# A change to a kernel

A Trainium2 kernel in raw Bass. Each change is traced through the code before it is run; then its result is given, and at the end why.

## The inputs

From the reference program:

~~~python
D_MODEL = 2048
BATCH = 1
SEQ = 256
DEPTH = 1
N_DIFF_HEADS = 8
DIFF_QK_DIM = 64
DIFF_V_DIM = 2 * DIFF_QK_DIM
N_DSA_HEADS = 8
DSA_HEAD_DIM = 128
N_IDX_HEADS = 16
IDX_DIM = 64
INDEX_TOPK = 256
D_FF = ((8 * D_MODEL // 3 + 255) // 256) * 256
ROPE_THETA = 500000.0
ROPE_FRACTION = 4
Q_BLOCK = 128
ADA_CHUNKS = 6
RMS_EPS = 1e-6
DIFF_Q = N_DIFF_HEADS * 2 * DIFF_QK_DIM
DIFF_K = N_DIFF_HEADS * 2 * DIFF_QK_DIM
DIFF_V = N_DIFF_HEADS * DIFF_V_DIM
DSA_Q = N_DSA_HEADS * DSA_HEAD_DIM
DSA_K = DSA_HEAD_DIM
DSA_V = DSA_HEAD_DIM
IDX_Q = N_IDX_HEADS * IDX_DIM
IDX_K = IDX_DIM
IDX_W = N_IDX_HEADS
PROJ_SIZES = (DIFF_Q, DIFF_K, DIFF_V, DSA_Q, DSA_K, DSA_V, IDX_Q, IDX_K, IDX_W)
PROJ_TOTAL = sum(PROJ_SIZES)
MIX_WIDTH = DIFF_V + N_DSA_HEADS * DSA_HEAD_DIM
GRID_W = 64
N_META = 16
EPS = 1e-6
NEG_INF = -1e30
NA_HEADS = 8
NA_HEAD_DIM = 128
NA_WIN_ROWS = 8
NA_WIN_COLS = 16
NA_COL_BLOCK = 16
NA_KEY_COLS = NA_COL_BLOCK + NA_WIN_COLS
MLA_HEADS = 8
MLA_Q_RANK = 512
def setup_inputs(seed=0):
    out = dict(first_inputs(seed))
    for name, value in second_inputs(seed + 1).items():
        if name != "x":
            out[name + "_2"] = value
    return out
def setup_inputs(seed=0):
    import zlib
    import numpy as np
    out = dict(_drawn_inputs(seed))
    spreads = {}
    factors = {'g_ffn_post': 3.429,
     'lambda_q1': 8.0,
     'na_q_g_2': 3.783,
     'na_k_g_2': 3.006,
     'na_meta_bias_2': 11.905,
     'mla_cq_g_2': 4.405,
     'mla_q_g_2': 4.319,
     'mla_k_g_2': 4.763,
     'conv_b_2': 30.433,
     'na_rpb_2': 5.655,
     'na_out_g_2': 2.758,
     'mla_out_g_2': 2.79,
     'ffn_norm_g_2': 4.083}
    for name, (base, spread) in spreads.items():
        noise = np.random.default_rng([zlib.crc32(name.encode()), seed]).standard_normal(out[name].shape)
        drawn = base * np.exp(spread * noise) if base else spread * noise
        out[name] = __import__('jax').numpy.asarray(drawn.astype(out[name].dtype))
    for name, factor in factors.items():
        out[name] = (out[name] * factor).astype(out[name].dtype)
    return out
~~~

## The kernel

This version passes the check below. Parts that the changes do not touch are left out, as marked.

~~~python
import math
from collections import deque
from contextlib import ExitStack
import numpy as np
import concourse.bass as bass
from concourse import mybir
P = 128
F32 = mybir.dt.float32
F32R = mybir.dt.float32r
I32 = mybir.dt.int32
ALU = mybir.AluOpType
ACT = mybir.ActivationFunctionType
# ... lines 13 to 110 left out
    def pe(self, fn, after=(), sig=None):
        return self.put("tensor", fn, after, sig, 1)
    def act(self, fn, after=(), sig=None):
        return self.put("scalar", fn, after, sig, 1)
    def dve(self, fn, after=(), sig=None):
        return self.put("vector", fn, after, sig, 1)
    def pool(self, fn, after=(), sig=None):
        return self.put("gpsimd", fn, after, sig, 1)
    def dma(self, out, src, after=(), sig=None):
# ... lines 120 to 139 left out
    def __init__(self, w, kts, cols, tiles, moving, n, evac, before=None, native=False, later=None, gap=2):
        self.w, self.kts, self.cols, self.tiles = w, kts, cols, tiles
        self.moving, self.n, self.evac, self.before = moving, n, evac, before
# ... lines 143 to 148 left out
def build(nc, io, out_dram):
    with ExitStack() as ctx:
# ... lines 151 to 162 left out
        def alias(name, off, shape, dt=F32):
# ... lines 164 to 207 left out
        free = [[] for _ in range(8)]
# ... lines 209 to 216 left out
        def mul(o, a, b, after=(), sig="dve_seq"):
            return dve(lambda e: e.tensor_tensor(o, a, b, ALU.mult), after, sig)
        def add(o, a, b, after=(), sig="dve_seq"):
            return dve(lambda e: e.tensor_tensor(o, a, b, ALU.add), after, sig)
        def sub(o, a, b, after=(), sig="dve_seq"):
            return dve(lambda e: e.tensor_tensor(o, a, b, ALU.subtract), after, sig)
        def vcopy(o, a, after=(), sig="dve_seq"):
            return dve(lambda e: e.tensor_copy(o, a), after, sig)
        def zero(o, after=(), sig="dve_seq"):
# ... lines 226 to 230 left out
        def stt(o, a, s, op0, b, op1, after=(), sig="dve_seq"):
            return dve(lambda e: e.scalar_tensor_tensor(out=o, in0=a, scalar=s, in1=b, op0=op0, op1=op1), after, sig)
        def add_max(o, a, b, mx, after=(), sig="dve_seq"):
            return dve(lambda e: e.tensor_tensor_reduce(out=o, in0=a, in1=b, scale=1.0, scalar=TAKEN, op0=ALU.add,
                                                        op1=ALU.max, accum_out=mx), after, sig)
        def recip(o, a, after=(), sig="dve_seq"):
            return dve(lambda e: e.reciprocal(o, a), after, sig)
        def acopy(o, a, after=(), sig="act_seq", scale=1.0):
            return act(lambda e: e.activation(o, a, ACT.Copy, scale=scale), after, sig)
        def afn(o, a, f, after=(), sig="act_seq", **kw):
            return act(lambda e: e.activation(o, a, f, **kw), after, sig)
        def mm(o, l, r, start=True, stop=True, after=(), sig=None, shared=False):
            return pe(lambda e: e.matmul(o, l, r, start=start, stop=stop, skip_group_check=shared), after, sig)
        def tr(o, a, k=P, after=(), sig=None):
            return pe(lambda e: e.transpose(o, a, con0[0:k, 0:k]), after, sig)
        bias_dram = nc.dram_tensor("na_bias", (8, 2, P, T), F32, kind="Internal").ap()
        plan = []
        at = {"dma": 0, "conv": 0, "ada": 0, "mm": 0, "slot": 0}
        ring, hi_ring = [], []
        los, adas = deque(), deque()
        user, taken = [None] * len(slot_off), [0] * len(slot_off)
        def take(slots, release):
            slot = min(slots, key=lambda s: taken[s])
            at["slot"] += 1
            taken[slot] = at["slot"]
            before, user[slot] = user[slot], release
            return slot, before
        def place(c, release):
            c["slot"], c["free"] = take(ring, release)
            c["release"] = release
            if c["kind"] == "mm" and not c["group"].native:
                c["hi"], c["hi_free"] = take(hi_ring, release)
            plan.append(c)
        def feed_dma(c):
            for src, o, w, k in c["src"]:
                c["land"] = dma(raw[c["slot"]][:, 0:k, o:o + w], src, [c["free"]], f"land{c['slot']}")
        def feed_conv(c):
            if c["kind"] == "ada":
                adas.extend((c, kk) for kk in range(c["k"]))
                return
            if c["group"].native:
                c["ready"] = c["land"]
                return
            k, w = c["k"], c["width"]
            r, h = raw[c["slot"]][:, 0:k, 0:w], whi[c["hi"]][:, 0:k, 0:w]
            t = acopy(h, r, [c["land"], c["hi_free"]], "w_hi")
            los.append((c, wlo[c["slot"]][:, 0:k, 0:w], r, h, t))
        def feed_adas(n):
            for _ in range(min(n, len(adas))):
                run_ada(*adas.popleft())
        def feed_los():
            while los:
                c, lo, r, h, t = los.popleft()
                c["ready"] = sub(lo, r, h.bitcast(F32), [t], "w_lo")
        def feed_dmas(end):
            while at["dma"] < min(len(plan), end):
                feed_dma(plan[at["dma"]])
                at["dma"] += 1
        def feed(n):
            feed_los()
            feed_adas(len(adas))
            feed_dmas(n + len(slot_off))
            while at["conv"] < len(plan) and at["conv"] <= n + 2 * AHEAD:
                if sum(c["kind"] == "mm" for c in plan[n + 1:at["conv"] + 1]) > AHEAD:
                    break
                feed_conv(plan[at["conv"]])
                at["conv"] += 1
        def plan_mm(group, i):
            kts = group.kts[i * CHUNK_K:(i + 1) * CHUNK_K]
            k = len(kts)
            at["mm"] += 1
            src, o = [], 0
            for lo, hi in group.cols:
                src.append((group.w[:, kts[0]:kts[0] + k, lo:hi], o, hi - lo, k))
                o += hi - lo
            place({"kind": "mm", "group": group, "kts": kts, "k": k, "src": src, "width": o, "first": i == 0,
                   "last": (i + 1) * CHUNK_K >= len(group.kts)}, ("mm_chunk", at["mm"]))
        def chunks_of(group):
            return (len(group.kts) + CHUNK_K - 1) // CHUNK_K
        def plan_group(group, between=None):
            for i in range(chunks_of(group)):
                plan_mm(group, i)
                if between:
                    between()
        def tiled(w):
            return w.rearrange("(k p) n -> p k n", p=P)
        w_ada = tiled(io["w_ada"])
        def plan_ada(g, i):
            at["ada"] += 1
            place({"kind": "ada", "g": g, "k0": i * CHUNK_K, "k": CHUNK_K,
# ... lines 321 to 327 stand in the diff
        m_banks, m_busy, m_given = [M_BANK, T_BANK], [False] * 8, [-9] * 8
        evac_due = [False] * 8
        def spawn(gen, lane=None):
            if lane is None:
                lane = turn[0] % 2
                turn[0] += 1
            lanes[lane].append(gen(lane))
        def lane_step(ln):
            if not lanes[ln]:
                return False
            try:
                return next(lanes[ln][0]) != "wait"
            except StopIteration:
                lanes[ln].popleft()
                return True
        def unit(keys, gen):
            waiting.append((keys, gen))
        def pipe_step(gap):
            step["now"] += 1
            moved = bool(active)
            for g in list(active):
                if next(g, "end") == "end":
                    active.remove(g)
            if waiting and step["now"] - step["last"] >= gap and all(k in tok for k in waiting[0][0]):
                g = waiting.popleft()[1](step["units"])
                step["units"] += 1
                step["last"] = step["now"]
                moved = True
                if next(g, "end") != "end":
                    active.append(g)
# ... lines 358 to 364 stand in the diff
                assert pump(), "side tasks wait for one another"
        def need(*keys):
            while any(k not in tok for k in keys):
                yield "wait"
        def wait_for(*keys):
            while any(k not in tok for k in keys):
                assert pump(), keys
        def take_m():
            yield
            while True:
                for b in m_banks:
                    if not m_busy[b] and not evac_due[b] and step["quarter"] - m_given[b] >= 2:
                        m_busy[b] = True
                        return b
                yield "wait"
        def pipe_banks():
            m_banks[:] = [M_BANK]
            while m_busy[S_BANK] or m_busy[T_BANK]:
                yield
        def give_m(b, *after):
            free[b] = list(after)
            m_busy[b] = False
            m_given[b] = step["quarter"]
        def side(quarter, gap):
            step["quarter"] += 1
            if quarter == 2:
                feed_los()
            feed_adas(ADAS[quarter - 1])
            if quarter % 2:
# ... lines 394 to 401 stand in the diff
                if g.before:
                    g.before()
                while any(evac_due[bank] for bank, _, _ in g.tiles):
                    assert pump(), "an evacuation waits"
            order = [(kk, i) for kk in range(c["k"]) for i in range(len(g.tiles))]
            if c["last"]:
                order.sort(key=lambda o: (o[1], o[0]))
            bank_done, freed = {}, {}
            quarter = 0
            for j, (kk, i) in enumerate(order):
                while 4 * j >= (quarter + 1) * len(order):
                    quarter += 1
                    side(quarter, g.gap)
                bank, off, at_col = g.tiles[i]
                first = c["first"] and kk == 0
                last = c["last"] and kk == c["k"] - 1
                o = ps[bank][:, at_col:at_col + g.n]
                start = first and at_col == 0
                sig = "mm_chunk" if j == len(order) - 1 else ("bank_done" if last else None)
                moving = g.moving(c["kts"][kk])
                hold = [c["ready"]] + (free[bank] if first else []) + moving[-1]
                if g.native:
                    t = mm(o, raw[c["slot"]][:, kk, off:off + P], moving[0], start, last, hold, sig, True)
                else:
                    h = whi[c["hi"]][:, kk, off:off + P]
                    mm(o, h, moving[0], start, False, hold, None, True)
                    mm(o, h, moving[1], False, False, (), None, True)
                    t = mm(o, wlo[c["slot"]][:, kk, off:off + P], moving[0], False, last, (), sig, True)
                if last:
                    bank_done[bank] = t
            if c["last"]:
                for i, (bank, off, at_col) in enumerate(g.tiles):
                    if g.later:
                        evac_due[bank] = True
                        unit(g.later, lambda u, i=i, bank=bank, g=g: g.evac(i, ps[bank], bank_done[bank], bank))
                    else:
                        freed.setdefault(bank, []).extend(g.evac(i, ps[bank][:, at_col:at_col + g.n], bank_done[bank]))
                free_banks(freed)
            side(4, g.gap)
        def free_banks(freed):
            for bank in freed:
                free[bank] = freed[bank]
        def evacuated(bank, *after):
            free[bank] = list(after)
            evac_due[bank] = False
        acc_free, acc_last = [None, None], [[None, None], [None, None]]
        def acc_of(g):
            return g // 4 if g < 8 else g % 2
        acc_due = [False, False]
        late_sums = []
        def run_ada(c, kk):
            g, k = c["g"], c["k0"] + kk
            while k == 0 and acc_due[acc_of(g)]:
                assert pump(), "a sum waits"
            a = acc[acc_of(g)][k % 2][:, :]
            w = raw[c["slot"]][:, kk, :]
            sig = "ada_chunk" if kk == c["k"] - 1 else "dve_seq"
            if k < 2:
                t = ts(a, w, csil[:, k:k + 1], ALU.mult, after=[c["land"], t_csil, acc_free[acc_of(g)]], sig=sig)
            else:
                t = stt(a, w, csil[:, k:k + 1], ALU.mult, a, ALU.add, [c["land"], acc_last[acc_of(g)][k % 2]], sig)
            acc_last[acc_of(g)][k % 2] = t
            if k == KD - 1:
                a, b = acc[acc_of(g)]
                t = add(a[:, :], a[:, :], b[:, :], acc_last[acc_of(g)], "ada_acc")
                acc_due[acc_of(g)] = True
                (late_sums if g >= 20 else lanes[2]).append(column_sums(g, t))
        def column_sums(g, t):
            mb = yield from take_m()
            for j in range(4):
                t1 = mm(ps[mb][:, j * P:(j + 1) * P], acc[acc_of(g)][0][:, j * P:(j + 1) * P], ones, True, True,
                        [t, t_con0] + free[mb], "ada_sum", shared=True)
            acc_free[acc_of(g)], acc_due[acc_of(g)] = t1, False
            yield
            tok["mod", g] = add(mod[:, 4 * g:4 * g + 4], ps[mb][:, :].rearrange("p (j c) -> p j c", j=4)[:, :, 0],
                                vn("b_ada", 4 * g, 4), [t1, t_vec], "mod")
            give_m(mb, tok["mod", g])
            if 4 <= g < 8:
                yield from ada_first(g - 4)
        def run(a, b):
            for n in range(a, b):
                if plan[n]["kind"] == "mm":
                    feed(n)
                    run_mm(plan[n])
# ... lines 486 to 492 stand in the diff
            if addend is None:
                tv = ts(v, total, 1.0 / n, ALU.mult, EPS, ALU.add, after, "rs_v")
            else:
                tv = stt(v, total, 1.0 / n, ALU.mult, addend, ALU.add, after, "rs_v")
            if m is not None:
                give_m(m, tv)
            if read:
                read(tv)
            tl = afn(r, v, ACT.Ln, [tv])
            te = afn(r, r, ACT.Exp, [tl], "rs_e", scale=-0.5)
            yield
            a = mul(t, r, r, [te])
            b = stt(t, t, -0.5, ALU.mult, v, ALU.mult, [a])
            return stt(dst, t, 1.5, ALU.add, r, ALU.mult, [b], sig)
        def t3(w):
            return [tmp[:, j, 0:w] for j in range(3)]
        def sum_squares(src_of, ready_of, count, width, step, dst, n, key, also=()):
            def gen(lane):
                while evac_due[O_BANK]:
                    yield "wait"
                ring = [tok.get(("sqr", i)) for i in range(4)]
                made = {}
                lag = min(step, 2)
                for j in range(count + lag):
                    if j < count:
                        yield from need(*ready_of(j))
                        made[j] = afn(SQR[:, j % 4, 0:width], src_of(j), ACT.Square,
                                      [tok[r] for r in ready_of(j)] + [ring[j % 4]], "sq")
                    k = j - lag
                    if k >= 0:
                        ring[k % 4] = mm(ps[O_BANK][:, 0:width], ones, SQR[:, k % 4, 0:width], k == 0, k == count - 1,
                                         [made[k]] + (free[O_BANK] if k == 0 else []), "sq_sum")
                        tok["sqr", k % 4] = ring[k % 4]
                    if j % step == step - 1 and k < count - 1:
                        yield
                yield from need(*also)
                def read(tv):
                    free[O_BANK] = [tv]
                tok[key] = yield from rsqrt_steps(dst, ps[O_BANK][:, 0:width], n, t3(width),
                                                  [ring[(count - 1) % 4]] + [tok[a] for a in also], read=read)
            return gen
        def ln_exp():
            act(lambda e: e.preload_act_table_set("natural_log_exp_and_others"))
        t_con1 = ("ld_con1", 16)
        t_vec = dma(vec[:, :], io["vecs"], [], "ld_vec")
        t_con0 = dma(con0[:, :], io["con0"], [], "ld_con0")
        R1 = Region(p_off)
        posi = alias("posi", p_off, [P, T], I32)
        OD = alias("OD", p_off, [P, 2, 8, P])
        IQ = R1.new("IQ", [P, 8, T])
        B2H = alias("B2H", R1.off, [P, 8, T], F32R)
        DQ = R1.new("DQ", [P, 8, T])
        B2L = alias("B2L", R1.off, [P, 8, T], F32R)
        DK = R1.new("DK", [P, 8, T])
        DV = R1.new("DV", [P, 2, 8, P])
        SQ = R1.new("SQ", [P, 8, T])
        SK = R1.new("SK", [P, T])
        SV = R1.new("SV", [P, 2, P])
        MI = R1.new("MI", [P, T])
        IKZ = R1.new("IKZ", [P, 2, T])
        SELB = R1.new("SELB", [P, 2, T])
        H = alias("H", R1.off, [P, KD, T])
        BH = R1.new("BH", [P, 8, T], F32R)
        BL = R1.new("BL", [P, 8, T], F32R)
        VRAW = R1.new("VRAW", [P, 4, T])
        sc_a = R1.new("sc_a", [P, T])
        sc_b = R1.new("sc_b", [P, T])
        assert R1.off <= slot_off[SLOTS]
        r = Region(side_off)
        ws = r.new("ws", [P, 2, T])
        we = r.new("we", [P, 2, T])
        kz = [r.new(f"kz{i}", [P, 2, T]) for i in range(2)]
        wa = [r.new(f"wa{i}", [P, T]) for i in range(2)]
        pT = [r.new(f"pT{i}", [P, 2, P]) for i in range(2)]
        wq = r.new("wq", [P, P])
        wt = [[r.new(f"wt{i}{j}", [P, T]) for j in range(2)] for i in range(2)]
        assert r.off <= side_off + SIDE
        t_pos = dma(posi[:, :], io["positions"].partition_broadcast(P), [], "ld_pos")
        t_csil = afn(csil[:, :], vn("c", 0, 16), ACT.Silu, [t_vec], "csil")
        t_kz = [pool(lambda e, i=i: e.memset(kz[i][:, :, :], 0.0), [], "kz_clear") for i in range(2)]
# ... lines 573 to 633 left out
        def evac_rope(tile_of, rot, cos, sin, key, base):
            def evac(i, acc_, done):
                j = base + i
                t = acopy(tile_of(j), acc_[:, 0:T], [done], "proj")
                spawn(rope(tile_of(j), c1(rot), cos, sin, (key, j), t))
# ... lines 639 to 651 left out
        def evac_v(base):
            def evac(i, acc_, done):
                wait_for(("dv", i) if base else "sv")
                t = acopy(VRAW[:, i, :], acc_[:, 0:T], [done, tok.get(("vraw", i))], "proj")
                spawn(to_tokens(VRAW[:, i, :], DV[:, :, base + i, :], ("dv", base + i), t, i))
                return [t]
            return evac
        def evac_misc(i, acc_, done):
            dst = [MI[:, :], SK[:, :], VRAW[:, 0, :]][i]
            t = acopy(dst, acc_[:, 0:T], [done], "proj")
            if i == 0:
                tok["mi"] = t
                spawn(index_keys, 0)
            elif i == 1:
                spawn(rope(dst, c1("rot128"), cos128, sin128, "sk", t), 1)
            else:
                spawn(to_tokens(dst, SV[:, :, :], "sv", t, 0), 1)
# ... lines 669 to 732 left out
                tok["selb", qt] = add(SELB[:, qt, qt * P:nk], SELB[:, qt, qt * P:nk], c1("tri"), [t], "selb")
                yield
        def st(u, i, n=1):
            return small[:, 64 + 16 * (u % 2) + i:64 + 16 * (u % 2) + i + n]
        def transposed(u, a, t, n):
            for k in range(n):
                t1 = tr(ps[T_BANK][:, k * P:(k + 1) * P], a[:, k * P:(k + 1) * P], after=[t] + free[T_BANK], sig="transposed")
            tok["wa", u % 2] = t1
            yield
            t1 = acopy(pT[u % 2][:, 0:n, :], ps[T_BANK][:, 0:n * P].rearrange("p (k d) -> p k d", d=P),
                       [t1, tok.get(("pT", u % 2))], "pT_copy")
            free[T_BANK] = [t1]
            yield
            return t1
        def diff_unit(h, qt):
            def gen(u):
                yield from pipe_banks()
                nk = (qt + 1) * P
                bank = S_BANKS[u % 2]
                if qt == 0:
                    for i in range(2):
                        r = slice(64 * i, 64 * i + 64)
                        tok["kz", h] = acopy(kz[h % 2][r, i, :], DK[r, h, :], [tok["dk", h], t_kz[h % 2], tok.get(("kzf", h % 2))], "kz")
                yield
                yield
                s2 = ps[bank][:, 0:2 * nk].rearrange("p (i k) -> p i k", i=2)
                t = mm(s2, DQ[:, h, qt * P:(qt + 1) * P], kz[h % 2][:, :, 0:nk],
                       after=[tok["dq", h], tok["kz", h]] + free[bank], sig="scores")
                tok["kzf", h % 2] = t
                yield
                mask = con1[:, CON1["tri"] - qt * P:CON1["tri"] + P]
                mx, nm, sm, rc, rl = st(u, 0, 2), st(u, 2, 2), st(u, 4, 2), st(u, 6, 2), st(u, 8)
                e2 = we[:, :, 0:nk]
                for i in range(2):
                    t1 = add_max(ws[:, i, 0:nk], s2[:, i, :], mask, mx[:, i:i + 1], [t, t_con1, tok.get("ws")])
                free[bank] = [t1]
                t1 = ts(nm, mx, -0.125, ALU.mult, after=[t1], sig="row_max")
                yield
                for i in range(2):
                    tok["ws"] = t2 = afn(e2[:, i, :], ws[:, i, 0:nk], ACT.Exp, [t1, tok.get("we")], "exps",
                                         bias=nm[:, i:i + 1], scale=0.125, accum_out=sm[:, i:i + 1])
                yield
                t = recip(rc, sm, [t2])
                t3_ = mul(rl, rc[:, 1:2], nlam, [t, tok["nlam"]])
                a = wa[u % 2][:, 0:nk]
                t = ts(a, e2[:, 0, :], rc[:, 0:1], ALU.mult, after=[t, tok.get(("wa", u % 2))])
                tok["we"] = t = stt(a, e2[:, 1, :], rl, ALU.mult, a, ALU.add, [t, t3_], "probs")
                yield
                yield
                t1 = yield from transposed(u, a, t, qt + 1)
                o = ps[O_BANK][:, 0:P]
                for k in range(qt + 1):
                    t2 = mm(o, pT[u % 2][:, k, :], DV[:, k, h, :], k == 0, k == qt, [t1, tok["dv", h]] + free[O_BANK], "weighed")
                tok["pT", u % 2] = t2
                yield
                t3_ = acopy(OD[:, qt, h, :], o, [t2, tok["selb", 1]], "diff_od")
                tok["od", h, qt] = afn(wq[:, :], o, ACT.Square, [t2], "diff_od", accum_out=small[:, 96 + 8 * qt + h:97 + 8 * qt + h])
                free[O_BANK] = [tok["od", h, qt]]
            return gen
        def diff_out(h0):
            def gen(lane):
                hs = range(h0, h0 + 4)
                yield from need(*[("od", h, qt) for h in hs for qt in range(2)])
                def v(o):
                    return small[:, o:o + 16].rearrange("p (t h) -> p t h", t=2)[:, :, h0:h0 + 4]
                t = yield from rsqrt_steps(v(160), v(96), P, [v(112), v(128), v(144)],
                                           [tok["od", h, qt] for h in hs for qt in range(2)])
                for h in hs:
                    for qt in range(2):
                        i = 160 + 8 * qt + h
                        t1 = acopy(OD[:, qt, h, :], OD[:, qt, h, :], [t], "diff_on", scale=small[:, i:i + 1])
                    mb = yield from take_m()
                    for qt in range(2):
                        t2 = tr(ps[mb][:, qt * P:(qt + 1) * P], OD[:, qt, h, :], after=[t1] + free[mb], sig="transposed")
                    t2 = acopy(BH[:, h, :], ps[mb][:, 0:T], [t2, tok["gd"]], "bd_hi", scale=gd)
                    yield
                    tok["bd", h] = stt(BL[:, h, :], ps[mb][:, 0:T], gd, ALU.mult, BH[:, h, :].bitcast(F32), ALU.subtract,
                                       [t2], "bd_lo")
                    give_m(mb, tok["bd", h])
            return gen
        DSA_SCALE = float(P) ** -0.5
        def dsa_unit(h, qt):
            def gen(u):
                nk = (qt + 1) * P
                bank = S_BANKS[u % 2]
                s = ps[bank][:, 0:nk]
                t = mm(s, SQ[:, h, qt * P:(qt + 1) * P], SK[:, 0:nk], after=[tok["sq", h], tok["sk"]] + free[bank], sig="scores")
                yield
                mx, nm, sm, rc = st(u, 0), st(u, 1), st(u, 2), st(u, 3)
                t1 = add_max(ws[:, 0, 0:nk], s, SELB[:, qt, 0:nk], mx, [t, tok["selb", qt], tok.get("ws")])
                free[bank] = [t1]
                t1 = ts(nm, mx, -DSA_SCALE, ALU.mult, after=[t1], sig="row_max")
                yield
                tok["ws"] = t2 = afn(we[:, 0, 0:nk], ws[:, 0, 0:nk], ACT.Exp, [t1, tok.get("we")], "exps", bias=nm,
                                     scale=DSA_SCALE, accum_out=sm)
                yield
                t = recip(rc, sm, [t2])
                a = wa[u % 2][:, 0:nk]
                tok["we"] = t = ts(a, we[:, 0, 0:nk], rc, ALU.mult, after=[t, tok.get(("wa", u % 2))], sig="probs")
                yield
                yield
                t1 = yield from transposed(u, a, t, qt + 1)
                o = ps[O_BANK][:, 0:P]
                for k in range(qt + 1):
                    t2 = mm(o, SV[:, k, :], pT[u % 2][:, k, :], k == 0, k == qt, [t1, tok["sv"]] + free[O_BANK], "weighed")
                tok["pT", u % 2] = t2
                hi, lo = B2H[:, h, qt * P:(qt + 1) * P], B2L[:, h, qt * P:(qt + 1) * P]
                t3_ = acopy(hi, o, [t2], "b2_hi")
                yield
                tok["b2", h, qt] = sub(lo, o, hi.bitcast(F32), [t3_], "b2_lo")
                free[O_BANK] = [tok["b2", h, qt]]
            return gen
        w_in = tiled(io["w_in"])
        all_k = list(range(KD))
        full = [(b, P * b, 0) for b in range(4)]
        turn3 = [0]
        def two_banks():
            a = turn3[0]
            turn3[0] += 2
            return [((a + b // 2) % 3, P * b, T * (b % 2)) for b in range(4)]
        def from_h(k):
            wait_for(("h", k))
            return AH[:, k, 0:T], AL[:, k, 0:T], [tok["h", k]]
        def from_h32(k):
            wait_for(("h32", k))
            return H[:, k, :], [tok["h32", k]]
        def iq_of(j):
            return IQ[:, j, :]
        g_iq0 = Group(w_in, all_k, [(4352, 4864)], two_banks(), from_h32, T, evac_rope(iq_of, "rot64", cos64, sin64, "iq", 0), native=True)
        g_misc = Group(w_in, all_k, [(5328, 5456), (4096, 4352)], [(3, 0, 0), (4, 128, 0), (4, 256, T)], from_h32, T, evac_misc, native=True)
        def w_in_group(c0, evac, native=False):
            return Group(w_in, all_k, [(c0, c0 + 512)], two_banks(), from_h32 if native else from_h, T, evac, native=native)
        g_iq1 = w_in_group(4864, evac_rope(iq_of, "rot64", cos64, sin64, "iq", 4), True)
        def dq_group(i):
            return w_in_group(512 * i, evac_rope(lambda j: DQ[:, j, :], "rot64", cos64, sin64, "dq", 4 * i), i == 0)
        def dk_group(i):
            return w_in_group(1024 + 512 * i, evac_rope(lambda j: DK[:, j, :], "rot64", cos64, sin64, "dk", 4 * i), i == 0)
        def sq_group(i):
            return w_in_group(3072 + 512 * i, evac_rope(lambda j: SQ[:, j, :], "rot128", cos128, sin128, "sq", 4 * i))
        def hook(group, fn):
            inner = group.before
            def before():
                if inner:
                    inner()
                fn()
            group.before = before
            return group
        END0, END1, IN_SQR = range(SLOTS, SLOTS + 3)
        ring[:] = [*range(SLOTS), END0]
        for g in range(4):
            for i in range(2 * KD // CHUNK_K):
                plan_ada(g + 4 * (i // 8), i % 8)
                if g and i in (4, 6, 8, 10):
                    plan_mm([g_misc, g_iq0][i % 4 // 2], 2 * (g - 1) + (i > 6))
        for i in range(4):
            plan_mm([g_misc, g_iq0][i % 2], 6 + i // 2)
        stage_b = len(plan)
        ring[:] = [*range(SLOTS), END0, IN_SQR]
        rest_ada = [(g, i) for g in range(8, 20) for i in range(KD // CHUNK_K)]
        def one_ada():
            if rest_ada:
                plan_ada(*rest_ada.pop(0))
        plan_group(g_iq1, one_ada)
        late = [dq_group(0), dk_group(0), w_in_group(2048, evac_v(0)), dq_group(1), dk_group(1), w_in_group(2560, evac_v(4)),
                sq_group(0), sq_group(1)]
        hook(late[0], lambda: spawn(index_scores, 0))
        for h in range(8):
            for qt in range(2):
                unit([("dq", h), ("dk", h), ("dv", h), ("selb", 1)], diff_unit(h, qt))
# ... lines 902 to 909 stand in the diff
            plan_group(g, one_ada)
        w_o = tiled(io["w_o"])
        def from_b(k):
            if k < 8:
                wait_for(("bd", k))
                return BH[:, k, :], BL[:, k, :], [tok["bd", k]]
            wait_for(("b2", k - 8, 0), ("b2", k - 8, 1))
            return B2H[:, k - 8, :], B2L[:, k - 8, :], [tok["b2", k - 8, 0], tok["b2", k - 8, 1]]
        def evac_o1(c):
            def evac(i, acc_, done):
                tok["mix1", 4 * c + i] = acopy(MIX[:, 4 * c + i, 0:T], acc_[:, 0:T], [done], "mix1")
                return [tok["mix1", 4 * c + i]]
            return evac
        def evac_o2(c):
            def evac(i, acc_, done):
                n = 4 * c + i
                tok["mix", n] = add(MIX[:, n, 0:T], acc_[:, 0:T], MIX[:, n, 0:T], [done, tok["mix1", n]], "mix")
                return [tok["mix", n]]
            return evac
        def start_o2():
            spawn(sum_squares(lambda k: MIX[:, k, 0:T], lambda k: [("mix", k)], KD, T, 2, rsA[:, 0:T], D, "r_mix"), 1)
        for half in range(2):
            ring[:] = [*range(5), END0] + ([] if half else [IN_SQR])
            for c in range(4):
                g = Group(w_o, list(range(8 * half, 8 * half + 8)), [(512 * c, 512 * c + 512)], two_banks(), from_b, T,
                          [evac_o1, evac_o2][half](c), start_o2 if half and c == 0 else None)
                plan_group(g, one_ada)
        while rest_ada:
            one_ada()
        user[END1] = plan[-1]["release"]
        ring[:] = [*range(5), END0, END1]
        R2 = Region(p_off)
        CH = R2.new("CH", [P, 24, T], F32R)
        CL = R2.new("CL", [P, 24, T], F32R)
        FFB = R2.new("FFB", [P, KD, T])
        assert R2.off <= slot_off[SLOTS + 1]
        r = Region(side_off)
        FU = r.new("FU", [P, 1, T])
        FA = r.new("FA", [P, 2, T])
        G = r.new("G", [P, 4, 260])
        SG = r.new("SG", [P, 4, T])
        CV = r.new("CV", [P, 2, T])
        MT = r.new("MT", [P, KD, NM])
        assert r.off <= side_off + SIDE
        def start_ffn1():
            wait_for("r_mix", *[("mod", g) for g in range(8, 20)])
            spawn(x1_tiles, 0)
            spawn(sum_squares(lambda k: X[:, k, 0:T], lambda k: [("x1", k)], KD, T, 1, rsB[:, 0:T], D, "rs1"), 1)
        def residual_tiles(Y, width, rs, ga, gs, name, key, after):
            t2 = None
            for k in range(KD + 1):
                if k < KD:
                    y = Y[:, k, 0:width]
                    t = mul(y, y, rs[:, 0:width], after)
                if k:
                    j = k - 1
                    tok[key, j] = stt(AL[:, j, 0:T], X[:, j, 0:T], gs[:, j:j + 1], ALU.mult, AH[:, j, 0:T].bitcast(F32),
                                      ALU.subtract, [t2], "m_lo")
                if k < KD:
                    tok[name, k] = stt(X[:, k, 0:T], y, ga[:, k:k + 1], ALU.mult, X[:, k, 0:T], ALU.add, [t], name)
                    t2 = acopy(AH[:, k, 0:T], X[:, k, 0:T], [tok[name, k]], "m_hi", scale=gs[:, k:k + 1])
                    yield
        def x1_tiles(lane):
            ga, gsf = fold[:, 16:32], fold[:, 32:48]
            ta = mul(ga, mod[:, 32:48], vn("g_attn_post", 0, 16), [tok["mod", g] for g in range(8, 20)])
            tg = stt(gsf, mod[:, 64:80], 1.0, ALU.add, vn("g_ffn_pre", 0, 16), ALU.mult)
            for j in (T, T + 1):
                t = acopy(AH[:, :, j], mod[:, 48:64], [tok["mod", 15]], "m_hi")
                sub(AL[:, :, j], mod[:, 48:64], AH[:, :, j].bitcast(F32), [t], "m_lo")
            yield from residual_tiles(MIX, T, rsA, ga, gsf, "x1", "m1", [tok["r_mix"], ta, tg])
            tok["ld_meta"] = dma(MT[:, :, :], io["metaT"], [], "ld_meta")
            tok["ld_mb"] = dma(MB[:, :, :], io["na_meta_bias"].partition_broadcast(P), [], "ld_mb")
            tok["con2"] = dma(con2[:, :], io["con2"], [tok["x1", KD - 1]], "ld_con2")
            expand_bias()
        def from_m1(k):
            wait_for(("m1", k))
            return AH[:, k, 0:NQ2], AL[:, k, 0:NQ2], [tok["m1", k]]
        def sc(i):
            return small[:, 176 + i:177 + i]
        def gate_unit1(i, acc_, done, bank):
# ... lines 990 to 1059 left out
        def gate_sums():
            lanes[2].extend(late_sums)
            late_sums.clear()
        def ffn1_down2():
            gate_sums()
            ln_exp()
            spawn(meta_tokens, 1)
            spawn(sum_squares(lambda k: FFB[:, k, :], lambda k: [("ff", k)], KD, T, 2, rsA[:, 0:T], D, "r_ff", ["rs2m"]), 1)
# ... lines 1068 to 1109 left out
        def start_b2():
# ... lines 1111 to 1118 left out
            spawn(x2_tiles, 0)
            spawn(sum_squares(lambda k: X[:, k, 0:T], lambda k: [("x2", k)], KD, T, 1, rsB[:, 0:T], D, "rs2"), 1)
# ... lines 1121 to 1132 left out
        def evac_ckv(i, acc_, done):
            wait_for("rs2")
            if i == 2:
                tok["kpe"] = mul(KR[:, :], acc_[:, 0:L], rsB[:, :], [done, tok["rs2"], tok["x2", KD - 1]], "kpe")
                spawn(pe_keys, 1)
# ... lines 1138 to 1142 left out
            if i == 1:
                spawn(sum_squares(lambda k: CK[:, k, :], lambda k: [("ck32", k)], 2, L, 2, RCK[:, :], 256, "rck", ["con2"]), 0)
            return [tok["ck32", i]]
        def evac_cq(i, acc_, done):
# ... lines 1147 to 1150 left out
            if i == 3:
                spawn(sum_squares(lambda k: CQ[:, k, :], lambda k: [("cq32", k)], 4, NQ2, 2, rsA[:, 0:NQ2], 512, "rcq"), 0)
# ... lines 1153 to 1177 left out
        def evac_qup(c):
            def evac(i, acc_, done):
# ... lines 1180 to 1183 left out
                if c == 2:
                    spawn(mla_q(i), 0)
                return [tok[key]]
            return evac
        def evac_kvup(c):
            def evac(i, acc_, done):
                wait_for("rck")
                h = 4 * (c % 2) + i
                if c < 2:
                    wait_for("rcq")
                    tok["kn32", h] = mul(KN[:, h, :], acc_[:, 0:L], RCK[:, :], [done, tok["rck"]], "kvup")
                    spawn(mla_k(h), 2)
                    if h == 7:
                        spawn(out_norm(rsA[:, 0:NQ2], "r_mla", [("bm", hh, 1) for hh in range(8)], SSA), 2)
# ... lines 1198 to 1200 left out
                spawn(tokens2(o, VB, h, ("vb", h), t, h), 1)
# ... lines 1202 to 1359 left out
        def evac_ka(c):
            def evac(i, acc_, done):
                h = 4 * c + i
                t = mul(KA[:, h, :], acc_[:, 0:L], rsB[:, :], [done], "ka32")
                spawn(na_normed(KA[:, h, :], L, v1("na_k_g"), ("ka", h), t))
                return [t]
            return evac
        def evac_qa(c):
            def evac(i, acc_, done):
# ... lines 1369 to 1371 left out
                spawn(na_normed(QA[:, h, :], NQ2, fold[:, 94:95], ("qa", h), t))
                if h == 7:
                    spawn(out_norm(rsB[:, 0:NQ2], "r_na", [("bn", hh, 1) for hh in range(8)], SSB), 2)
                return [t]
            return evac
        def evac_va(c):
            def evac(i, acc_, done):
# ... lines 1379 to 1381 left out
                spawn(tokens2(SQR[:, i, :], VA, h, ("va", h), t, i), 1)
# ... lines 1383 to 1461 left out
        def start_out2():
            pad("bn", BNH, BNL)
            spawn(sum_squares(lambda k: X[:, k, :], lambda k: [("x3", k)], KD, NQ2, 2, rsA[:, 0:NQ2], D, "rs3"), 1)
# ... lines 1465 to 1542 left out
        spawn(tables, 1)
        spawn(sum_squares(lambda k: X[:, k, 0:T], lambda k: [("x", k)], KD, T, 4, rsA[:, 0:T], D, "rx", ["ln_exp"]), 0)
# ... lines 1545 to 1608 left out
~~~

## The check

Each version is built for the chip and then run in the instruction-level simulator with its race detector on. The run must end, and the outputs must be finite and agree with the reference within bounds. A version can fail by a data race, a semaphore race, a deadlock, NaN or inf, wrong values, a read of memory that it has not written, or a refusal by the build. The simulator fills memory that was never written with NaN and refuses most reads of bytes that still belong to an earlier tile.

## Change 1, to the kernel above

~~~diff
--- before.py
+++ after.py
@@ -321,7 +321,7 @@
                    "src": [(w_ada[:, i * CHUNK_K:(i + 1) * CHUNK_K, g * CHUNK_W:(g + 1) * CHUNK_W], 0, CHUNK_W, CHUNK_K)]},
                   ("ada_chunk", at["ada"]))
         tok = {}
-        lanes = [deque(), deque(), deque()]
+        lanes = [deque() for _ in range(4)]
         turn = [0]
         waiting, active = deque(), deque()
         step = {"now": 0, "last": -9, "units": 0, "quarter": 0}
@@ -358,7 +358,7 @@
             return moved
         def pump():
             step["quarter"] += 1
-            moved = [pipe_step(1)] + [lane_step(ln) for ln in range(3)]
+            moved = [pipe_step(1)] + [lane_step(ln) for ln in range(4)]
             return any(moved) or step["quarter"] - max(m_given) <= 2
         def drain():
             while any(lanes) or waiting or active:
@@ -394,8 +394,8 @@
                 lane_step(0)
                 return
             pipe_step(gap)
-            lane_step(1)
-            lane_step(2)
+            for ln in range(1, 4):
+                lane_step(ln)
         def run_mm(c):
             g = c["group"]
             if c["first"]:
@@ -486,7 +486,7 @@
                 elif n < stage_b:
                     feed(n)
                     step["quarter"] += 1
-                    for ln in range(3):
+                    for ln in range(4):
                         lane_step(ln)
         def rsqrt_steps(dst, total, n, bufs, after, sig="rstd", addend=None, m=None, read=None):
             v, r, t = bufs
@@ -902,8 +902,8 @@
         for h in range(8):
             for qt in range(2):
                 unit([("sq", h), "sk", "sv", ("selb", 1)], dsa_unit(h, qt))
-        hook(late[3], lambda: spawn(diff_out(0), 0))
-        hook(late[6], lambda: spawn(diff_out(4), 0))
+        hook(late[3], lambda: spawn(diff_out(0), 3))
+        hook(late[6], lambda: spawn(diff_out(4), 3))
         for g in late:
             if not g.native:
                 ring[:], hi_ring[:] = [*range(5), END0, IN_SQR], range(5, 9)
~~~

### Trace

1. Hunks, in order:
 - `lanes` grows from three deques to four.
 - `pump` steps lanes 0 to 3.
 - `side` steps lanes 1, 2 and 3 after `pipe_step(gap)`; the early return still steps lane 0 alone.
 - The stage-b branch of `run` steps four lanes.
 - `diff_out(0)` and `diff_out(4)` are spawned on lane 3 instead of lane 0. They touch `small` columns 96 to 175, `OD`, `BH`, `BL`, one bank from `take_m`, and the signals rs_v, rs_e, act_seq, dve_seq, rstd, diff_on, transposed, bd_hi, bd_lo.

2. Is lane 3 ever left unstepped? `pump`, `side` and the stage-b loop all include it, and `drain` tests `any(lanes)`. `spawn(gen, 3)` does `lanes[3].append(gen(3))`. `diff_out`'s `gen(lane)` never reads `lane`, so no two-entry array is indexed with 3. Default spawns still use `turn[0] % 2`, and explicit lanes 0, 1 and 2 keep their numbers. `turn` is not advanced by an explicit lane either way, so the rope parity is unchanged. Closed.

3. What did lane 0 order before? At late[3], lane 0 may hold `index_scores` (spawned at late[0]) and ropes; `diff_out(0)` stood behind them. It now starts at once, but opens with `yield from need(*[("od", h, qt) ...])`. The units that make `od` are gated by `[("dq", h), ("dk", h), ("dv", h), ("selb", 1)]`. `selb` 1 is set near the end of `index_scores`, so its essential work is issued before any `od` token exists. The dependence once given by lane order is carried by tokens.

4. Can `tok["gd"]` be missing when lane 3 arrives sooner? Its producer stands in left-out lines. It is used only after the `od` tokens of four heads, which themselves needed `tok["nlam"]` and `selb`. Whether gd is produced by then cannot be read from the printed lines. No printed lane 0 task spawned between the old and new positions is named for it, so this remains a small residual.

5. `OD` lies at `p_off`, over `IQ` (2*8*128 = 2048 elements against 8*256 = 2048). Its first write is `acopy(OD[:, qt, h, :], o, [t2, tok["selb", 1]])`, unchanged. `diff_out` rescales it in place after `t`, whose chain starts from all eight `od` tokens. The transposes wait on `t1`, the qt = 1 copy; both rescales are on ScalarE, a strict FIFO according to the Trainium skill's ScalarE/PSUM account of queues. Heads: h = 0 first, h = 3 last for `diff_out(0)`; h = 4 to 7 for the second. The rows are disjoint from those the units still write.

6. `BH`/`BL` lie over `H` (8 + 8 tiles = KD = 16). Are native matmuls still reading `H` when lane 3 writes `BH`? Native groups are misc, iq0, iq1, dq 0 and dk 0. The hook sits on late[3] (dq 1), so late[0] and late[1] have already been traced in full. `acopy(BH[:, h, :], ...)` waits on `t2`, a transpose later in the TensorE stream than all those matmuls. The Trainium skill (TensorE page) states that matmuls complete in program order, so that wait covers their reads. The `BL` write waits on the `BH` copy. A faster lane cannot move either ahead of the hook. Closed by the hook's position and `[t2, tok["gd"]]`.

7. `small`: for `diff_out(0)`, `v(o)` selects h 0 to 3 of both halves from bases 96, 112, 128, 144 and 160. Example: v(96) covers 96 to 99 and 104 to 107. Units for h = 4 to 7 accumulate at `96 + 8 * qt + h`, that is 100 to 103 and 108 to 111. Disjoint. `st` spans 64 to 95 and `sc` begins at 176. The two `diff_out` generators share lane 3, so they remain serial. The scratch is `small`, not `tmp`, so a lane 0 or lane 1 user of `t3(w)` is not met. Other left-out users of `small` in this window cannot be checked.

8. PSUM bank choice. Lane 0 can now ask for a bank while `diff_out` holds one. `take_m` sets `m_busy[b] = True` and returns in the same generator step; another lane sees it busy and yields "wait". Trip h = 0: `m_banks` is `[M_BANK]` after `pipe_banks`. The transposes wait on `t1` and `free[mb]`, ScalarE reads after `t2`, one yield passes, then VectorE reads after the ScalarE copy. `give_m(mb, tok["bd", h])` sets `free[mb]` to that last read. The next user waits on it, and `step["quarter"] - m_given[b] >= 2` delays it further. Trips h = 3 and h = 7 are alike. TensorE, ScalarE and VectorE never share the bank unordered here.

9. Could holding that bank jam the tracer? Between `take_m` and `give_m` the generator has one plain `yield` and no `need`, so it releases at its next step. In `pump` lanes 0 to 2 are stepped before lane 3, and their tasks are finite. While lane 3 waits for the quarter gap, `step["quarter"] - max(m_given) <= 2` keeps `pump` true; a holder's next step otherwise counts as movement. `from_b(k)` calls `wait_for(("bd", k))`, which pumps all four lanes. No cycle appears.

10. Device deadlock: could a PE transpose now sit ahead of work it depends on? Every token `diff_out` waits on is already recorded, hence from an instruction already traced. Weight slot releases are counts of `mm_chunk` and `ada_chunk`, which `diff_out` does not signal. Moving it adds no forward wait.

11. Signals: rs_v and bd_lo come from VectorE, rs_e, diff_on and bd_hi from ScalarE, transposed from TensorE. Each of these names is raised by one engine in the printed lines. Interleaved `rsqrt_steps` already occurs between lanes 0 and 1. The body of `put` is left out, but a token is taken at the time of issue, so more interleaving only shifts counts.

12. What now runs earlier on lane 0? Ropes for dq 1, dk 1 and sq, and some `to_tokens`. `SQ` has its own space. `VRAW` reuse keeps `wait_for(("dv", i))` and `tok.get(("vraw", i))`. Could earlier sq ropes let a DSA unit write `B2H` over `DQ` too soon? `waiting` is a FIFO with all 16 diff units ahead. The first DSA unit writes `B2H[:, 0]` after its own weighed matmul, long behind diff head 0 in TensorE order. `B2H[:, 7]` comes 14 units later. `B2L` over `DK` meets the `kz` copies, which sit earlier in the unit order and are awaited by their score matmuls. Closed.

13. Later reuse: `CH` over `OD`, `B2H` and `B2L` follows the `w_o` groups, which wait for every `bd` and `b2`. `x1_tiles` on lane 0 waits for `r_mix`, which needs all `mix` tiles, so dropping `diff_out` from lane 0 releases nothing early.

14. Weighing: the riskiest new access is the `BH` write over `H`, closed by the TensorE-order transposes behind the late[3] hook; next is the shared M bank, closed by `m_busy` and `free[mb]`. The residue is gd's producer and the lane scratch of left-out rope code. The forecast is that the version passes.

Verdict before the run: it passes the check (chance of passing: 88 in 100).

### Result

The version failed with a data race.

~~~text
RaceCondition: Single-core race (core 0)
READ(ws_135) without proper synchronization with prior op WRITE(ws_135) which is DVE instruction #726, but this READ is only synchronized with DVE instructions through #725.
Prior Instruction I-7871 : DVE TENSOR_TENSOR_REDUCE_ADD_MAX wait:S[selb]>=1 out=[dt.float32@ws_135_set:[[512, 128], [1, 128]], dt.float32@small_58_set+64:[[208, 128], [1, 1]]] in=[dt.float32@ps3_set:[[512, 128], [1, 128]], dt.float32@SELB_128_set:[[512, 128], [1, 128]], -300000000000000000000000000000000000000, 1] isa_opcode=174 verify=True op_name=TENSOR_TENSOR_REDUCE_ADD_MAX rd1_en=True subdim=0 shape=CustomDveShape.TTSS imm2=0.0 row=1 perf_max=0 stateful=False 
Current Instruction I-2662 : ACT Activation wait:S[probs]>=15 out=[dt.float32@we_136_set:[[512, 128], [1, 256]], dt.float32@small_58_set+84:[[208, 128], [1, 1]]] in=[dt.float32@ws_135_set:[[512, 128], [1, 256]], dt.float32@small_58_set+82:[[208, 128], [1, 1]], 0.125, 0] func=ActivationFunctionType.Exp  update:S[exps]++1
~~~

## Trying a fix

The prior write is a `dsa_unit` `add_max`: qt 0, even u, 128 columns, DVE #726. The current read is a `diff_unit` Exp: qt 1, odd u, `probs`>=15, so unit 15, synchronized through #725. Unit 15 started at step s issues scores at s+2, `add_max` and `row_max` at s+3, Exp at s+4. `dsa_unit` lacks the two leading yields: unit 16, started at s+2, overwrites `ws` at s+3, before `tok["ws"]` names unit 15's Exp. Previously `diff_out(4)` on lane 0, waiting for every `od`, likely held back an sq rope and thereby unit 16; moving it to lane 3 removed that. The handover needs explicit order. Key `("od", 7, 1)` supplies it once for `ws`, `we` and `tok["we"]`; the `waiting` FIFO covers later units. Within each family the spacing is uniform.

~~~diff
--- before.py
+++ after.py
@@ -902,5 +902,5 @@
         for h in range(8):
             for qt in range(2):
-                unit([("sq", h), "sk", "sv", ("selb", 1)], dsa_unit(h, qt))
+                unit([("sq", h), "sk", "sv", ("selb", 1), ("od", 7, 1)], dsa_unit(h, qt))
         hook(late[3], lambda: spawn(diff_out(0), 3))
         hook(late[6], lambda: spawn(diff_out(4), 3))
~~~

Unit 16 now starts only after unit 15 has recorded its Exp, `probs` and `od`, so its `add_max` waits on the right `ws` token. Unit 15 needs no sq token, so the key closes no cycle, and `diff_out` stays on lane 3. No space or signal count changes. What remains is a second ordering accident in left-out rope or scratch code, exposed by the freer lane 0, which the first race may have hidden. Chance of passing: 86 in 100.

The patched version passed the check.

The pass confirms that ordering unit 16 after unit 15 closes the race; it does not show which lane held the sq rope, a guess at left-out lines, and the patched version was not run on a chip. "waiting for every `od`" is wrong: `diff_out(4)` needs heads 4 to 7. The key cures the fault but over-orders: it waits for `od` at s+10 and gives up the overlap of the two units. `diff_out` stays on lane 3.

## Why change 1 failed

`tok.get("ws")` orders a write only after the `Exp` recorded when the write is traced. Two active generators that share `ws` are therefore safe only if the younger reaches `add_max` after the older has traced its `Exp`. The code of the two kinds of unit does not give this at gap 2. Before the change, likely the rope's delay behind `("od", 7, 1)` did.

With the key, unit 16 fetches the token of unit 15's `Exp`, so the DSA `add_max` is covered by a real wait. A chip could read overwritten scores without it: the Trainium skill's architecture page calls unsynchronised access by independent engines a real hazard.

The trace in hindsight. No step visited `ws`. Step 12 asked what runs earlier on lane 0 and named the sq ropes. It then checked only `SQ`, `VRAW`, `B2H` and `B2L`, taking unit FIFO order as sufficient. FIFO fixes the order of starting, not the order in which two active generators trace their reads and writes. Step 11's general claim that more interleaving only shifts counts is false as well: interleaving also decides which token `tok.get("ws")` returns.

Counting the yields would have shown it. Before `add_max`, `diff_unit` has three beyond `pipe_banks`, and `dsa_unit` has one. The same offset also brings the DSA `Exp` into `we` at s+4, before unit 15's `probs` read is traced at s+5. That second hazard was missed too. So were two on PSUM banks. Unit 16 traces its transposes into `T_BANK` at s+7, before unit 15's `pT` copy is traced at s+8. It traces its weighed matmul into `O_BANK` at s+9, before unit 15's `od` reads are traced at s+10. In the patched version unit 16 starts after all of these.

Step 3's claim that tokens carry what lane order gave was argued for `index_scores` only. Lane 0 had also likely kept `("sq", 0)` behind `("od", 7, 1)`, a delay that no key in `unit([("sq", h), "sk", "sv", ("selb", 1)], dsa_unit(h, qt))` replaced.

To carry over. When a change lets a generator of one kind start close behind another kind that shares scratch buffers or banks, count the yields of both up to each shared write and read. Confirm that the token for the earlier read is recorded before the later write fetches it, or that another wait orders the two.
